# A change to a kernel

A Trainium2 kernel in Tile. Each change is traced through the code before it is run; then its result is given, and at the end why.

## The inputs

From the reference program:

~~~python
D_MODEL = 1024
BATCH = 1
SEQ = 1024
DEPTH = 1
RET_HEADS = 4
RET_DK = 256
RET_DV = 512
RET_CHUNK = 128
RET_QK_W = RET_HEADS * RET_DK
RET_V_W = RET_HEADS * RET_DV
ATT_GROUPS = ((128, 1), (512, 4), (2048, 16))
N_ATT_GROUPS = len(ATT_GROUPS)
ATT_HEADS_PER_GROUP = 4
ATT_HEAD_DIM = 128
ATT_GROUP_W = ATT_HEADS_PER_GROUP * ATT_HEAD_DIM
N_ATT_HEADS = N_ATT_GROUPS * ATT_HEADS_PER_GROUP
REL_BUCKETS = 32
REL_MAX_DIST = 2048
D_FF = 4 * D_MODEL
N_BRANCHES = 2
RMS_EPS = 1e-6
GN_EPS = 1e-5
ROPE_BASE = 10000.0
IN_SIZES = ([RET_QK_W, RET_QK_W, RET_V_W, RET_V_W]
            + [ATT_GROUP_W] * (3 * N_ATT_GROUPS)
            + [D_MODEL] * N_BRANCHES)
IN_COLS = sum(IN_SIZES)
IN_OFFSETS = [sum(IN_SIZES[:i + 1]) for i in range(len(IN_SIZES) - 1)]
kernel_name = "hybrid_retention_dilated_attn_block"
_drawn_inputs = setup_inputs
def setup_inputs(seed: int = 0) -> dict:
    key = jax.random.key(seed)
    ks = jax.random.split(key, 18)
    nrm = jax.random.normal
    f32 = jnp.float32
    return {
        "x": nrm(ks[0], (BATCH, SEQ, D_MODEL), f32),
        "c": nrm(ks[1], (BATCH, D_MODEL), f32),
        "w_ada": nrm(ks[2], (DEPTH, D_MODEL, 6 * D_MODEL), f32) * D_MODEL ** -0.5,
        "b_ada": nrm(ks[3], (DEPTH, 6 * D_MODEL), f32) * 0.02,
        "norm1_g": 1.0 + 0.02 * nrm(ks[4], (DEPTH, D_MODEL), f32),
        "w_in": nrm(ks[5], (DEPTH, D_MODEL, IN_COLS), f32) * D_MODEL ** -0.5,
        "rel_bias": nrm(ks[6], (REL_BUCKETS, N_ATT_HEADS), f32) * 0.5,
        "ret_gn_g": 1.0 + 0.02 * nrm(ks[7], (DEPTH, RET_V_W), f32),
        "ret_gn_b": 0.02 * nrm(ks[8], (DEPTH, RET_V_W), f32),
        "w_ret_out": nrm(ks[9], (DEPTH, RET_V_W, D_MODEL), f32) * RET_V_W ** -0.5,
        "w_att_out": nrm(ks[10], (DEPTH, ATT_GROUP_W, D_MODEL), f32) * ATT_GROUP_W ** -0.5,
        "w_o": nrm(ks[11], (DEPTH, D_MODEL, D_MODEL), f32) * D_MODEL ** -0.5,
        "norm2_g": 1.0 + 0.02 * nrm(ks[12], (DEPTH, D_MODEL), f32),
        "w_ff1": nrm(ks[13], (DEPTH, D_MODEL, D_FF), f32) * D_MODEL ** -0.5,
        "w_ff2": nrm(ks[14], (DEPTH, D_FF, D_MODEL), f32) * D_FF ** -0.5,
        "norm_f_g": 1.0 + 0.02 * nrm(ks[15], (D_MODEL,), f32),
    }
def setup_inputs(seed=0):
    import zlib
    import numpy as np
    out = dict(_drawn_inputs(seed))
    spreads = {}
    factors = {'norm1_g': 5.291,
     'ret_gn_g': 21.418,
     'ret_gn_b': 21.525,
     'norm2_g': 13.749,
     'norm_f_g': 21.063,
     'rel_bias': 14.762}
    for name, (base, spread) in spreads.items():
        noise = np.random.default_rng([zlib.crc32(name.encode()), seed]).standard_normal(out[name].shape)
        drawn = base * np.exp(spread * noise) if base else spread * noise
        out[name] = __import__('jax').numpy.asarray(drawn.astype(out[name].dtype))
    for name, factor in factors.items():
        out[name] = (out[name] * factor).astype(out[name].dtype)
    return out
~~~

## The kernel

This version passes the check below. Parts that the changes do not touch are left out, as marked.

~~~python
import itertools
import math
from contextlib import ExitStack
import numpy as np
import concourse.bass as bass
import concourse.tile as tile
from concourse import mybir
from concourse._compat import with_exitstack
F32 = mybir.dt.float32
F32R = mybir.dt.float32r
AF = mybir.ActivationFunctionType
ALU = mybir.AluOpType
AX = mybir.AxisListType
P = 128
D = 1024
S = 1024
NK = D // P
H = 4
C = 128
NC = S // C
DV = 512
DFF = 4096
NEG = -1e30
RMS_EPS = 1e-6
GN_EPS = 1e-5
QSCALE = 128 ** -0.5
GROUPS = ((128, 1), (512, 4), (2048, 16))
COVER = ((0, 1, 2, 3), (4, 5, 6), (9,))
GATES = tuple(i for i in range(16) if not any(i in c for c in COVER))
# ... lines 30 to 37 stand in the diff
VC_N1 = 0
VC_N2 = 8
VC_NF = 16
VC_BADA = 24
VC_GNG = 72
VC_GNB = 88
VC_W = 104
class Steps:
# ... lines 46 to 49 left out
    def mark(self):
        self.marks.append(sum(len(loads) for loads, _, _ in self.steps))
    def add(self, body, loads=(), manual=False):
        self.steps.append((list(loads), body, manual))
    def run(self, pre):
        nc = self.nc
        flat = [ld for loads, _, _ in self.steps for ld in loads]
        raws = {}
        state = {"issued": 0, "used": 0, "hold": len(flat)}
        def issue(hold=None):
            state["hold"] = hold or state["hold"]
            while state["issued"] < min(state["hold"], state["used"] + self.depth):
                i = state["issued"]
                raw = self.pool.tile([P, 1024], F32, tag="raw", name=f"raw{i}")
                src = flat[i][0]
# ... lines 65 to 67 left out
        results = [[] for _ in self.steps]
        def weights_of(s):
            return sum(getattr(p, "weight", False) for _, p in self.steps[s][0])
        def prepare(s, room, only=False):
# ... lines 72 to 74 left out
            while len(results[s]) < len(loads):
# ... lines 76 to 80 left out
                elif only:
# ... lines 82 to 84 left out
                results[s].append(prep(raws.pop(state["used"])))
                state["used"] += 1
                issue()
        pre(issue, lambda room: prepare(0, room), self.marks + [len(flat)])
        for s, (loads, body, manual) in enumerate(self.steps):
# ... lines 90 to 92 left out
            if manual:
                body(lambda room=3 - mine, only=False: prepare(s + 1, room, only), *args)
            else:
                room = 3 - max(mine, 1)
                for t in (s + 1, s + 2):
                    if t < len(self.steps) and self.steps[t][2] and not self.steps[t][0]:
                        break
                    if t < len(self.steps) and room > 0:
                        done = sum(getattr(p, "weight", False) for _, p in self.steps[t][0][:len(results[t])])
# ... lines 102 to 107 left out
def block_kernel(ctx, tc, io, stop=None, dbg=None):
    nc = tc.nc
    ctx.enter_context(tc.manual_schedule())
    def fv(t):
        return t.bitcast(F32)
    dram = ctx.enter_context(tc.tile_pool(name="dram", bufs=1, space=bass.MemoryType.DRAM))
    cst = ctx.enter_context(tc.tile_pool(name="cst", bufs=1))
# ... lines 115 to 126 left out
    def ps_mm(name):
        return PS["p"].tile([P, 2, 512], F32, tag="mm", bufs=2, name=name)
    def ps_s(name, shape=(P, 512)):
        return PS["p"].tile(list(shape), F32, tag="s", bufs=PS["n"], name=name)
    vec = cst.tile([P, VC_W], F32, name="vec")
    ct = cst.tile([P, CS_W], F32, name="ct")
    mods = cst.tile([P, 48], F32, name="mods")
# ... lines 134 to 140 stand in the diff
    gnv = gnt[:, :32], gnt[:, 32:]
    ident = ct[:, CS_ID:CS_ID + P]
    ones = ct[:, CS_ONE:CS_ONE + 1]
    mhalf = ct[:, CS_MH:CS_MH + 8]
    SH1, SC1, G1, SH2, SC2, G2 = (8 * i for i in range(6))
    steps = Steps(nc, wraw, 3)
    def split_w(raw):
        hi = whl.tile([P, 1024], F32R, tag="wh", name=raw.name + "h")
        lo = whl.tile([P, 1024], F32R, tag="wl", name=raw.name + "l")
        nc.scalar.copy(hi, raw)
# ... lines 151 to 153 left out
    def mm3(outs, w, xs, first, last, skip=False):
        wh, wl = w
        for o, (xh, xl) in zip(outs, xs):
            nc.tensor.matmul(o, wl, xh, start=first, stop=False, skip_group_check=skip)
        for o, (xh, xl) in zip(outs, xs):
            nc.tensor.matmul(o, wh, xl, start=False, stop=False, skip_group_check=skip)
        for o, (xh, xl) in zip(outs, xs):
            nc.tensor.matmul(o, wh, xh, start=False, stop=last, skip_group_check=skip)
# ... lines 162 to 166 left out
    class Blocks:
# ... lines 168 to 172 left out
        def prep(self, *items):
            for q, n in items:
# ... lines 175 to 186 left out
                kind = self.slots.pop(0)
                t = self.place(kind, f"{self.name}w{q}{n}")
                nc.scalar.copy(t[:, :512], src)
# ... lines 190 to 192 left out
        def flush(self):
            if self.low:
                _, _, t, src = self.low
                self.low = None
                nc.vector.tensor_sub(t[:, 512:], src, fv(t[:, :512]))
        def mm(self, q, n, ms=range(4)):
# ... lines 199 to 202 left out
            if ps[bank] is None:
                ps[bank] = ps_s(f"{self.name}p{q}{bank}")
            t, kind = self.w[q, n]
            for m in ms:
                mm3([ps[bank]], (t[:, m * P:m * P + P], t[:, 512 + m * P:512 + m * P + P]), [self.x[OPERAND[n], m]],
                    m == 0 and n not in ("12", "s4", "22"), m == 3, True)
            if ms[-1] == 3 and self.kept(kind):
                self.slots.append(kind)
        def post(self, q, n):
            a, d, b, c = self.ps[q]
            if n == "11":
                self.t[q] = self.temps(f"{self.name}t{q}")
                nc.scalar.copy(self.t[q][0], a)
# ... lines 216 to 221 left out
            elif n == "12":
                self.out(q, "11", a)
            elif n == "22":
                self.out(q, "21", c, u)
            elif n == "s4":
                self.out(q, "12", u, d)
        def run(self, items, sums, before=lambda q, n: None, after=lambda q, n: None, ahead=()):
            items_ahead = lambda i: i + 1 < len(items) and items[i + 1][1] in ahead
            for i, (q, n) in enumerate(items):
# ... lines 231 to 233 left out
                    self.post(q, n)
                while sums and len(self.slots) > 1:
                    self.prep(sums.pop(0))
                if not items_ahead(i):
                    self.flush()
                if n not in ahead:
                    self.post(q, n)
# ... lines 241 to 246 stand in the diff
    hl = [hpool.tile([P, S], F32R, name=f"hl{k}") for k in range(NK)]
    def halves(h, l):
        return [(h[:, :512], l[:, :512]), (h[:, 512:], l[:, 512:])]
    hx = [halves(hh[k], hl[k]) for k in range(NK)]
    decay = right0.tile([P, H * C], F32, name="decay")
    cs = right0.tile([P, 2, S], F32, name="cossin")
    x_ctx = ExitStack()
# ... lines 254 to 261 left out
    bias_d = [[dram.tile([P, 384], F32, name=f"biasd{g}_{a}") for a in range(4)] for g in range(3)]
    early = {}
    def early_load(k):
        for i in (SC1 + k, SH1 + k):
            early[i] = x4(f"em{i}")
            nc.sync.dma_start(early[i], io["w_ada"][i])
        nc.sync.dma_start(xt[k], io["xT"][k])
    def rstd_rows(acc, name, pool, meanwhile=None):
        nb = acc.shape[1] // P
        ss = ps_s(name + "ss")
        for b in range(nb):
# ... lines 273 to 275 left out
        return rstd_of(ss[:, :nb], name, pool)
    def rstd_of(ss, name, pool):
        nb = ss.shape[1]
        rs = pool.tile([P, 8], F32, tag="rs", bufs=2, name=name + "rs")
        nc.vector.tensor_scalar(rs[:, :nb], ss, 1.0 / D, RMS_EPS, op0=ALU.mult, op1=ALU.add)
        nc.gpsimd.tensor_tensor(rs[:, :nb], rs[:, :nb], mhalf[:, :nb], op=ALU.pow)
        return rs
    def rstd_bcast(rs, b0, nb, name):
        rb = ps_s(name + "rb")
        for b in range(nb):
            nc.tensor.matmul(rb[:, b * P:(b + 1) * P], rs[:, b0 + b:b0 + b + 1].to_broadcast([P, P]),
                             ident, start=True, stop=True)
        return rb[:, :nb * P]
# ... lines 289 to 295 left out
    def startup(issue, prepare, limits):
# ... lines 297 to 301 left out
        nc.sync.dma_start(crow, io["c"])
        xn = [x4(f"xn{b}") for b in range(NC)]
        for b in range(NC):
            nc.sync.dma_start(xn[b], io["x"][b])
            if b == 1:
                nc.sync.dma_start(rel[:32], io["rel_bias"])
                for g in range(3):
                    nc.sync.dma_start(bias_cut(onehot, g)[:33], io["onehot"][:, 384 * g:384 * g + 384])
# ... lines 310 to 351 left out
    def mod_prep(i):
        def prep(raw):
            nc.vector.scalar_tensor_tensor(raw, raw, 1.0, cb, op0=ALU.mult, op1=ALU.mult,
                                           accum_out=mods[:, i:i + 1])
            nc.vector.tensor_add(mods[:, i:i + 1], mods[:, i:i + 1], vec[:, VC_BADA + i:VC_BADA + i + 1])
        return prep
    def mod_load(i):
        return io["w_ada"][i], mod_prep(i)
    def h1_mods(k):
        sh = mods[:, SH1 + k:SH1 + k + 1]
# ... lines 362 to 382 left out
        for i, _ in enumerate(gen):
# ... lines 384 to 387 left out
        for _ in gen:
# ... lines 389 to 391 left out
        for i, _ in enumerate(main):
# ... lines 393 to 398 left out
    R = {}
    def open_ret():
        x_ctx.close()
        R["p"] = ret_ctx.enter_context(tc.tile_pool(name="ret", bufs=1, reuse_waits="tile"))
        R["state"] = R["p"].tile([P, 2, DV], F32, name="state")
        R["sh"] = R["p"].tile([P, 2, DV], F32R, name="stateh")
        R["sl"] = R["p"].tile([P, 2, DV], F32R, name="statel")
    def etile(name, dt=F32):
        return R["p"].tile([P, 1024], dt, tag="E", bufs=12, name=name)
# ... lines 408 to 432 left out
    def dma_sum(out, x, y):
        flat = lambda t: t.rearrange("p a b -> p (a b)").rearrange("p (a b) -> p a b", b=2048)
        nc.gpsimd.dma_start(flat(out), flat(x))
        nc.gpsimd.dma_start(flat(out), flat(y), accum_op=ALU.add, max_dma_last_dim=8192)
# ... lines 437 to 446 left out
    hd = {}
    NG = H * NC
    qk_d = [dram.tile([P, 4, S], F32, name=f"qkd{h}") for h in range(H)]
    v_d = [dram.tile([P, NC, 2, DV], F32, name=f"vd{h}") for h in range(H)]
    def fetch(i):
        h, c = divmod(i, NC)
        if i > 1:
            hd["qk", i] = R["p"].tile([P, 4, C], F32, tag="qk", bufs=4, name=f"qk{h}{c}")
# ... lines 455 to 465 left out
        hd["v", i] = v
        nc.sync.dma_start(fv(v), v_d[h][:, c])
    def flat(ps):
        return ps.rearrange("p a b -> p (a b)")
    def jit_qk(i):
        src = hd["qk", i]
        if i > 1:
            t = R["p"].tile([P, 2, 4, C], F32R, tag="j", bufs=2, name=f"j{i}")
# ... lines 474 to 476 left out
        nc.scalar.copy(t[:, 0], src)
        nc.gpsimd.tensor_sub(t[:, 1], src, fv(t[:, 0]))
        hd["j", i] = t
    def s_kt(i):
        p = R["p"]
        g = i
        h, c = divmod(g, NC)
        t = hd["j", g]
        ps = ps_s(f"sT{h}{c}")
        for i in range(2):
            nc.tensor.matmul(ps[:, :2 * C], t[:, 0, 2 + i, :], t[:, :, i, :], start=i == 0, stop=False,
                             skip_group_check=True)
            nc.tensor.matmul(ps[:, :C], t[:, 1, 2 + i, :], t[:, 0, i, :], start=False, stop=i == 1,
                             skip_group_check=True)
        pk = ps_s(f"kT{h}{c}", (P, 2, P)) if c < NC - 1 else None
        if pk is not None:
            for i in range(2):
                nc.tensor.transpose(pk[:, i, :], hd["qk", g][:, 2 + i], ident)
        sm = p.tile([P, C], F32, tag="sm", bufs=1, name=f"sm{h}{c}")
        smh = p.tile([P, C], F32R, tag="smh", bufs=2, name=f"smh{h}{c}")
        sml = p.tile([P, C], F32R, tag="sml", bufs=2, name=f"sml{h}{c}")
        nc.scalar.copy(sm, ps[:, :C])
        nc.vector.tensor_add(sm, sm, ps[:, C:2 * C])
        nc.vector.tensor_mul(sm, sm, decay[:, h * C:(h + 1) * C])
        nc.scalar.copy(smh, sm)
        nc.vector.tensor_sub(sml, sm, fv(smh))
        hd["s", g] = (smh, sml)
        if pk is not None:
            kd = ct[:, CS_KDEC + h:CS_KDEC + h + 1]
            kh = p.tile([P, 2, P], F32R, tag="kh", bufs=1, name=f"kh{h}{c}")
            kl = p.tile([P, 2, P], F32R, tag="kl", bufs=1, name=f"kl{h}{c}")
            nc.scalar.mul(kh, pk, kd)
            nc.vector.scalar_tensor_tensor(flat(kl), flat(pk), kd, fv(flat(kh)), op0=ALU.mult, op1=ALU.subtract)
            hd["k", g] = (kh, kl)
    def on_T(h, c):
        po = ps_s(f"oT{h}{c}", (P, 4, P))
        on = hd["o", h, c]
        if c == 0:
            hd["on", h] = [etile(f"on{h}{e}") for e in range(4)]
        for e in range(4):
            nc.tensor.transpose(po[:, e, :], on[:, e * P:(e + 1) * P], ident)
        for e in range(4):
            nc.scalar.copy(hd["on", h][e][:, c * C:(c + 1) * C], po[:, e, :])
    def u_final(h, es=range(4)):
        for e in es:
            i = h * 4 + e
            t = hd["on", h][e]
            for hf in range(2):
                neg = 16 if hf == i % 2 else 0
                b = t[:, 512 * hf:512 * hf + 512]
                nc.scalar.activation(b, b, AF.Identity, scale=gnv[0][:, neg + i:neg + i + 1],
# ... lines 528 to 533 stand in the diff
        if g + 3 < NG:
            fetch(g + 3)
        if c % 4 == 0:
            hd["rgw"] = w
            hd["rgp"] = ps_mm(f"rg{h}{c}")
        if c in (4, 5):
            hd["srg", h, c - 2] = etile(f"srg{h}{c - 2}")
            nc.sync.dma_start(hd["srg", h, c - 2], srg_d[h][c - 4])
        ks = range(2 * (c % 4), 2 * (c % 4) + 2)
        if g == 0:
# ... lines 544 to 564 stand in the diff
        po = ps_s(f"o{h}{c}")
        if c > 0:
            t = hd["j", g]
            for i in range(2):
# ... lines 569 to 577 stand in the diff
            on_T(*divmod(g - 1, NC))
        if g > 0:
            proj_mm(hd["rgp"], hd["rgw"], ks[1:])
        bn = p.tile([P, 6], F32, tag="bn", bufs=2, name=f"bn{h}{c}")
        ba = p.tile([P, 2], F32, tag="ba", bufs=2, name=f"ba{h}{c}")
# ... lines 583 to 594 stand in the diff
        if h > 0 and c < 4:
            u_final(h - 1, (c,))
    def wsplit(ap):
        return ap, split_w
    va_d = [dram.tile([S, 512], F32, name=f"vad{g}") for g in range(3)]
    aq_d = {(p, g, a): dram.tile([P, S], F32, name=f"aqd{p}{g}{a}") for p in range(2) for g in range(3) for a in range(2)}
    h12_d = [dram.tile([P, 2, 512], F32, name=f"h12d{m}") for m in range(4)]
    av = {}
    def av_k(g, k, w):
        ws = slice((k % 2) * 512, (k % 2) * 512 + 512)
        if k == 0:
            av[g] = [ps_s(f"av{g}{c}") for c in range(NC)]
# ... lines 607 to 612 left out
        for group in groups:
            for c in range(NC):
                for x, j in group:
                    nc.tensor.matmul(av[g][c], x[k][:, c * C:(c + 1) * C], w[j][:, ws], start=k == 0 and (x, j) == parts[0],
                                     stop=k == NK - 1 and (x, j) == parts[2], skip_group_check=True)
        for c in range(NC) if k == NK - 1 else ():
            if c % 2 == 0:
                t = x4(f"avo{g}{c}")
            o = t[:, DV * (c % 2):DV * (c % 2) + DV]
            nc.scalar.copy(o, av[g][c])
            nc.sync.dma_start(va_d[g][c * C:(c + 1) * C], o)
    def split_first(raw):
        hi = whl.tile([P, 1024], F32R, tag="wh", name=raw.name + "h")
        lo = whl.tile([P, 1024], F32R, tag="wl", name=raw.name + "l")
        nc.scalar.copy(hi, raw)
        first["lows"].append(lambda: nc.vector.tensor_sub(lo, raw, fv(hi)))
        return hi, lo
    split_first.weight = True
    def av_first(kk):
        def body(ahead, w):
            for k in (2 * kk, 2 * kk + 1):
                if k == 0:
                    for j, rb in enumerate(first["rb"]):
                        nc.scalar.copy(rb1[:, 512 * j:512 * j + 512], rb)
                if k % 2 == 0:
                    ahead(1)
                if k + 1 < NK:
                    h1_mods(k + 1)
                    h1_scale(k + 1)
                    if first["lows"]:
                        first["lows"].pop(0)()
# ... lines 644 to 646 left out
                    elif k + 2 < NK:
# ... lines 648 to 671 left out
    def sums_of_h(name):
        low = None
        for m in range(4):
# ... lines 675 to 677 left out
            sh = mods[:, SH1 + k:SH1 + k + 1]
# ... lines 679 to 699 left out
    def av_step(g, kk):
        def body(w):
            if (g, kk) == (1, 0):
# ... lines 703 to 705 left out
                sh = mods[:, SH1:SH1 + NK].rearrange("p (m j) -> p m j", j=2)
# ... lines 707 to 725 left out
    PAIRS = [{"r": r_pairs, "a": a_pairs, "g": g_pairs, "s": s_pairs}[i].pop(0) for i in "rsrarsrarsrarsraggagga"]
# ... lines 727 to 729 left out
        pair = PAIRS[q]
# ... lines 731 to 747 left out
        pair = PAIRS[q]
# ... lines 749 to 775 left out
    def rotate(q):
        _, t, h = PAIRS[q]
# ... lines 778 to 791 left out
    def queries_keys(ahead):
        sums_of_h("t4")
        for _ in range(4):
# ... lines 795 to 804 left out
        def after(q, n):
# ... lines 806 to 809 left out
            if n == ORDER[-1] and PAIRS[q][0] == "r":
                while turns:
                    drain(turns.pop())
# ... lines 813 to 819 left out
        while turns:
            drain(turns.pop())
        values(ahead)
    VPLAN = {"11": ("11", 1, "a"), "12": ("21", 1, "b"), "s1": ("t1", 1, "c"), "s2": ("t2", -1, "a"),
             "s3": ("t3", -1, "a"), "22": ("t4", -1, "a"), "s4": ("22", 1, "c")}
    VSEQ = [(hp, n) for hp in range(2) for n in VPLAN]
# ... lines 826 to 829 left out
    def v_load(i):
        hp, n = VSEQ[i]
# ... lines 832 to 834 left out
    def v_w(i, j):
        lo, hi, sign = V["w", i, j], v_place(i, "h", j), float(VPLAN[VSEQ[i][1]][1])
        nc.scalar.activation(hi, fv(lo), AF.Copy, scale=sign)
        V["w", i, j] = hi, lo
        V["low", i, j] = lo, hi, sign
    def v_low(i, j):
        lo, hi, sign = V.pop(("low", i, j))
        if sign > 0:
            nc.vector.tensor_sub(lo, fv(lo), fv(hi))
        else:
            nc.vector.scalar_tensor_tensor(lo, fv(lo), -1.0, fv(hi), op0=ALU.mult, op1=ALU.subtract)
    def v_mm(i, p):
        hp, n = VSEQ[i]
        x, _, bank = VPLAN[n]
        new = n in ("11", "12", "s1")
        if new:
            V["ps", bank, p] = ps_s(f"v{bank}{hp}{p}")
        for m in range(4):
            xh, xl = (t[:, p * P:p * P + P] for t in XA[x, m])
            wh, wl = (t[:, 512 * (m % 2):512 * (m % 2) + 512] for t in V["w", i, m // 2])
            mm3([V["ps", bank, p]], (xh, xl), [(wh, wl)], new and m == 0, m == 3, True)
    def v_post(i, p):
        hp, n = VSEQ[i]
# ... lines 858 to 861 left out
        if n in ("11", "s2"):
            nc.scalar.copy(r1, ps)
# ... lines 864 to 868 left out
        if n != "s4" and i > len(VSEQ) - 4:
            t = x4(f"vo{i}{p}", F32R).rearrange("p (a b) -> p a b", a=2)
        elif n != "s4":
            t = wraw.tile([P, 2, DV], F32R, tag="raw", name=f"vo{i}{p}")
        if n == "22":
            nc.scalar.mul(t[:, 0], ps, -1.0)
            nc.vector.scalar_tensor_tensor(t[:, 1], ps, -1.0, fv(t[:, 0]), op0=ALU.mult, op1=ALU.subtract)
        else:
            src, dst = {"12": (r1, r1), "s3": (r2, r2), "s4": (r1, r2)}[n]
            (nc.vector.tensor_sub if n == "s3" else nc.vector.tensor_add)(dst, src, ps)
            nc.scalar.copy(t[:, 0], dst)
# ... lines 880 to 885 stand in the diff
            v_low(0, j)
# ... lines 887 to 892 stand in the diff
                    v_post(*V["post"].pop())
                V["post"].append((i, p))
                if p < 2 and i < last:
                    v_w(i + 1, p)
                    if p:
# ... lines 898 to 903 stand in the diff
                    first["release"]()
                if i == last - 1 and p in (1, 2):
                    jit_qk(p - 1)
                if i == last - 1 and p == 3:
                    ahead(2)
                if i == last and p == 0:
# ... lines 910 to 912 left out
        v_post(*V["post"].pop())
# ... lines 914 to 916 left out
        s_kt(0)
        banks(False)
    for kk in range(4):
        steps.add(av_first(kk), [(io["w_av"][kk], split_first)], manual=True)
    for g in (1, 2):
        for kk in range(4):
# ... lines 923 to 935 stand in the diff
    def open_att():
        ret_ctx.close()
        r0.close()
        A["r1"] = right_ctx.enter_context(tc.tile_pool(name="right1", bufs=1, side="right", reuse_waits="tile"))
        A["p"] = att_ctx.enter_context(tc.tile_pool(name="att", bufs=1, reuse_waits="tile"))
    def ring(name, dt=F32R):
# ... lines 942 to 956 left out
    def by_blocks(ps, g):
        v = flat(ps)
# ... lines 959 to 974 left out
    def bias_load(pair):
        bt = A["p"].tile([P, 1280], F32, tag="bias", name=f"bias{pair}")
        A["bias"] = bt
# ... lines 978 to 988 left out
    def bias_of(g, a, full):
        bt = A["bias"]
# ... lines 991 to 994 left out
    def q_prep(pair, g, a):
        def prep(raw):
            hi, lo = ring(f"qh{pair}{g}{a}"), ring(f"ql{pair}{g}{a}")
            nc.scalar.mul(hi, raw, QSCALE)
            nc.vector.scalar_tensor_tensor(lo, raw, QSCALE, fv(hi), op0=ALU.mult, op1=ALU.subtract)
            A["q", g, a] = (hi, lo)
        return prep
# ... lines 1002 to 1007 left out
    def scores_gen(pair, g, a):
        p = A["p"]
        (qh, ql), (kh, kl) = A["q", g, a], A["k", g, a]
        t = p.tile([P, GW[g]], F32, tag=f"P{g}", bufs=2, name=f"P{pair}{g}{a}")
        A["P", g, a] = t
        for bank in SB[g]:
# ... lines 1014 to 1023 left out
            if all(x[1] == n for x in cols):
# ... lines 1025 to 1032 left out
                nb = len(bank)
# ... lines 1034 to 1039 left out
    def scores_end(pair, g, a):
        p, t, st = A["p"], A["P", g, a], A["st"]
        if g == 0:
            nc.vector.reduce_max(st[:, g, 0:1, a], t[:, 0:128], axis=AX.X)
            nc.vector.reduce_max(st[:, g, 1:8, a], t[:, 128:].rearrange("p (b x) -> p b x", b=7), axis=AX.X)
        elif g == 1:
            tv = t.rearrange("p (r x) -> p r x", r=4)
            sv = st[:, g].rearrange("p (r n) x -> p r n x", n=2)
            nc.vector.reduce_max(sv[:, :, 0, a], tv[:, :, 0:128], axis=AX.X)
            nc.vector.reduce_max(sv[:, :, 1, a], tv[:, :, 128:384], axis=AX.X)
        else:
            nc.vector.reduce_max(st[:, g, :, a], t.rearrange("p (b x) -> p b x", b=8), axis=AX.X)
        ng = p.tile([P, 8], F32, tag="ng", bufs=2, name=f"ng{pair}{g}{a}")
        nc.vector.tensor_scalar_mul(ng, st[:, g, :, a], -1.0)
        for blk in range(8):
            v = pslice(g, t, blk)[0]
            nc.scalar.activation(v, v, AF.Exp, bias=ng[:, blk:blk + 1], accum_out=st[:, g, blk, 2 + a:3 + a])
    def v_rows(pair, g, j):
# ... lines 1058 to 1060 left out
        elif g == 1:
# ... lines 1062 to 1069 left out
    def v_fetch(pair, g):
        for j in range(2):
            lo = A["l", g, j] = v_tile(pair, g, j, "vl")
            nc.sync.dma_start(fv(lo).rearrange("p (a b) -> p a b", a=4), v_rows(pair, g, j))
    def v_split(pair, g):
        for j in range(2):
            lo = A["l", g, j]
            hi = v_tile(pair, g, j, "vh")
            nc.scalar.copy(hi, fv(lo))
# ... lines 1079 to 1085 left out
    def natural(t, g, x):
        if g == 0:
            ap = [[x, P], [P * x, 8], [1, x]]
        elif g == 1:
# ... lines 1090 to 1095 left out
    def stats_out(pair, g):
        if g == 1:
            A["stn"] = A["p"].tile([P, 3, 8, 4], F32, tag="stn", name=f"stn{pair}")
        d = dram.tile([S, 4], F32, name=f"std{pair}{g}")
        nc.sync.dma_start(natural(d, g, 4), blocks(A["st"][:, g], g))
        nc.sync.dma_start(A["stn"][:, g], natural(d, 0, 4))
    def weights(pair):
        p, st = A["p"], A["st"]
# ... lines 1104 to 1109 stand in the diff
        for g in range(3):
# ... lines 1111 to 1120 stand in the diff
        A["w", 0] = wt[:, 0]
        ds = [dram.tile([S, 2], F32, name=f"wtd{pair}{g}") for g in (1, 2)]
        for g in (1, 2):
            nc.sync.dma_start(natural(ds[g - 1], 0, 2), wt[:, g])
        for g in (1, 2):
            nc.sync.dma_start(blocks(wg[:, g - 1], g), natural(ds[g - 1], g, 2))
            A["w", g] = wg[:, g - 1]
# ... lines 1128 to 1142 left out
    def pv_tr(pair, g, a, bank):
        p, t = A["p"], A["P", g, a]
        pt = ps_s(f"pt{pair}{g}{a}{bank[0]}")
        for i, (q, half, k) in enumerate(bank):
# ... lines 1147 to 1150 left out
        nc.scalar.copy(ph[:, :n], pt[:, :n])
        nc.vector.tensor_sub(pl[:, :n], pt[:, :n], fv(ph[:, :n]))
        return ph, pl
    def pv_mm(g, a, bank, pt, acc, seen):
        ph, pl = pt
        runs = []
        for i, (q, half, k) in enumerate(bank):
            if runs and runs[-1][2] == k and q == runs[-1][1] + runs[-1][3] and q % 4 != 0:
                runs[-1][3] += 1
            else:
                runs.append([i, q, k, 1])
        for i, q, k, n in runs:
            cs = slice(i * 128, (i + n) * 128)
# ... lines 1164 to 1168 left out
            nc.tensor.matmul(o, v[1], ph[:, cs], start=first, stop=False, skip_group_check=True)
            nc.tensor.matmul(o, v[0], pl[:, cs], start=False, stop=False, skip_group_check=True)
            nc.tensor.matmul(o, v[0], ph[:, cs], start=False, stop=True, skip_group_check=True)
    def pv_end(pair, g, a, acc):
        f = flat(acc)
        sumt = A["P", 0, a][:, :1024]
        if g == 0:
            nc.scalar.copy(sumt, f)
# ... lines 1177 to 1180 left out
        if g == 2:
# ... lines 1182 to 1184 left out
            nc.scalar.copy(ah, sumt)
            nc.vector.tensor_sub(al, sumt, fv(ah))
            A["att", h] = (ah, al)
    def pv(pair, *groups):
# ... lines 1189 to 1191 left out
        def mm(g, a, bank, pt):
            if (g, a) not in accs:
                accs[g, a] = (ps_mm(f"pv{pair}{g}{a}"), set())
# ... lines 1195 to 1199 left out
        for item in items:
            if item[2] is PT[item[0]][0]:
                del A["scaled", item[0], item[1]]
            queue.append((*item, pv_tr(pair, *item)))
            yield item is items[2]
            if len(queue) == 3:
                yield mm(*queue.pop(0))
# ... lines 1207 to 1219 left out
    combos = [(g, a) for g in (1, 2, 0) for a in range(2)]
    def att_step(pair, i):
        g, a = combos[i]
        def body(*args):
            ps = ps_mm(f"ak{pair}{i}")
            gen = proj_gen(ps, args[-1])
            if i == len(combos) - 1:
                v_fetch(pair, 0)
            if i > 0:
                last = combos[i - 1]
                weave(gen, NK, scores_gen(pair, *last), len(SB[last[0]]), lag=2)
            elif pair == 0:
# ... lines 1232 to 1237 stand in the diff
                result_sums()
                open_att()
                args[0](3)
            else:
                weave_pv(at(gen, 0, lambda: v_split(0, 2)), NK - 1, 0, 2)
            if i == 0:
                A["st"] = A["p"].tile([P, 3, 8, 4], F32, tag="st", name=f"st{pair}")
                bias_load(pair)
            k_split(pair, g, a, ps)
            if i > 0:
                scores_end(pair, *last)
                if last[1] == 1:
                    stats_out(pair, last[0])
        return body
    def cover_step(pair, n):
        i = COVER[pair][n]
        def body(*args):
            ps = ps_mm(f"gate0{i}")
            gen = proj_gen(ps, args[-1])
            if n == 0:
                v_fetch(pair, 1)
                weave(gen, 6, scores_gen(pair, *combos[-1]), len(SB[0]), lag=2, rest=False)
                drain(gen)
                scores_end(pair, *combos[-1])
# ... lines 1262 to 1264 left out
            elif n == 1:
                drain(at(gen, 4, lambda: v_split(pair, 0)))
            elif n == 2:
# ... lines 1268 to 1275 left out
                t = A["r1"].tile([P, S], F32, tag="att", bufs=8, name=f"g0{i}s")
            else:
                t = ring(f"g0{i}s", F32)
            nc.scalar.activation(t, flat(ps), AF.Sigmoid)
            nc.sync.dma_start(gate_d[i], t)
        return body
    for pair in range(2):
# ... lines 1283 to 1290 stand in the diff
            steps.add(cover_step(pair, n), more + [wsplit(io["w_gate"][len(COVER[0]) * pair + n])], manual=n == 2)
    G = {}
    gate_ctx = ExitStack()
    mh_ctx = ExitStack()
    def gate_step(w):
        ps = ps_mm("gate9")
# ... lines 1297 to 1302 left out
        nc.scalar.activation(t, flat(ps), AF.Sigmoid)
# ... lines 1304 to 1310 left out
    steps.add(gate_step, [wsplit(io["w_gate"][len(COVER[0] + COVER[1])])])
    def open_mh():
        hpool_ctx.close()
        G["mh"] = mh_ctx.enter_context(tc.tile_pool(name="mh", bufs=1, reuse_waits="tile"))
        nc.vector.scalar_tensor_tensor(a2, mods[:, SC2:SC2 + NK], 1.0, vec[:, VC_N2:VC_N2 + NK],
                                       op0=ALU.add, op1=ALU.mult)
        G["mp"] = mh_ctx.enter_context(tc.tile_pool(name="mp", bufs=1, reuse_waits="tile"))
        sh = mods[:, SH2:SH2 + NK].rearrange("p (m j) -> p m j", j=2)
        nc.vector.tensor_sub(dsh, sh[:, :, 0], sh[:, :, 1])
    def mh(name):
        return G["mh"].tile([P, 512], F32R, tag="mh", bufs=32, name=name)
    def k4_mm(ps, w, f, xs, ks=range(4)):
        for k in ks:
            mm3(ps if isinstance(ps, list) else [ps[:, 0, :], ps[:, 1, :]], wk(w, 4 * f + k), xs[k], k == 0, k == 3)
    def att_out_step(j):
        def body(w):
# ... lines 1327 to 1330 left out
            pss = [ps_mm(f"ao{j}{f}") for f in range(2)]
# ... lines 1332 to 1342 left out
            for f in range(2):
# ... lines 1344 to 1346 left out
                nc.vector.tensor_mul(m, m, flat(ps))
# ... lines 1348 to 1351 left out
    Q = {"ps": {}, "post": [], "last": [], "todo": []}
# ... lines 1353 to 1496 left out
    steps.add(ret_out, manual=True)
# ... lines 1498 to 1619 left out
    def x_split(name, m, src, pool, tag, bufs, k=None):
# ... lines 1621 to 1629 left out
        sh = mods[:, SH2 + k:SH2 + k + 1]
        nc.scalar.activation(hi, src, AF.Identity, bias=sh)
# ... lines 1632 to 1801 left out
        _, bank, (r, t), sign = PLAN[SEQ[i][1]]
# ... lines 1803 to 1934 left out
    steps.add(ff1, manual=True)
    steps.add(ff2_blocks, manual=True)
    behind = []
    for c in range(2 * NS, 7):
        for j in range(4):
            steps.add(ff2(c, j), [wsplit(io["w_ff2"][4 * (c - 2 * NS) + j])] + behind)
            behind = [(a_d[4 * c + 4 + j], a_prep(4 * c + 4 + j))]
    for r in range(3):
        for j in range(4):
            steps.add(ff2_last(r, j), behind + [(io["w_ff2"][28 - 8 * NS + j], last_prep(j))] if r == 0 else [])
# ... lines 1945 to 1950 left out
def _cols(w):
    k, n = w.shape
    return np.ascontiguousarray(w.reshape(k // P, P, n // P, P).transpose(2, 1, 0, 3)).reshape(n // P, P, -1)
def _pairs(w):
    k, n = w.shape
    t = w.reshape(k // 256, 2, P, n // 256, 2, P).transpose(3, 4, 2, 1, 0, 5)
    return np.ascontiguousarray(t).reshape(n // P, P, -1)
def _k4(w):
    k = w.shape[0]
    t = w.reshape(k // 512, 4, P, 4, 2, P).transpose(0, 3, 2, 4, 1, 5)
    return np.ascontiguousarray(t).reshape(k // 512 * 4, P, 1024)
def _quads(w):
    k = w.shape[0]
    t = w.reshape(k // 1024, 4, 2, P, 2, 2, 2, P).transpose(0, 6, 2, 4, 3, 5, 1, 7)
    return np.ascontiguousarray(t).reshape(-1, P, 1024)
def _blocks(w):
    t = _quads(w).reshape(2, 4, 2, P, 1024).transpose(1, 3, 0, 2, 4)
    return np.ascontiguousarray(t.reshape(4, P, 4, 1024).transpose(0, 2, 1, 3))
def _vblocks(w):
    t = w.reshape(4, 2, P, 2, 2, 512).transpose(4, 1, 2, 3, 0, 5)
    return np.ascontiguousarray(t.reshape(4, P, 4, 1024).transpose(0, 2, 1, 3))
def _vcols(w, width):
# ... lines 1973 to 1975 left out
    return np.ascontiguousarray(t).reshape(n * (NK // kk), P, 1024)
def _vec(v):
    return np.asarray(v).reshape(-1, P).T
def _constants():
    f = np.float32
    half = 128
    inv = (f(10000.0) ** (-np.arange(half, dtype=f) / f(half))).astype(f)
    ang = inv[:, None] * np.arange(S, dtype=f)[None, :]
    cossin = np.stack([np.cos(ang), np.sin(ang)], axis=1).astype(f)
    cst = np.zeros((P, CS_W), f)
    decay = np.zeros((P, H * C), f)
    cst[:, CS_ID:CS_ID + P] = np.eye(P, dtype=f)
    i = np.arange(C, dtype=np.float64)
    for h in range(H):
        lg = math.log(GAMMA[h])
# ... lines 1991 to 1998 stand in the diff
        large = 16 + (np.log(np.maximum(d, 1).astype(f) / f(16)) / f(math.log(2048 / 16)) * f(16)).astype(np.int32)
        return np.where(d < 16, d, np.minimum(large, 31))
    onehot = np.zeros((33, 3, 384), f)
    y = np.arange(384)
    m = 255 - y
    for g, (win, dil) in enumerate(GROUPS):
        if g < 2:
            ok, dist = (m >= 0) & (m <= 128), np.clip(m, 0, 128) * dil
        else:
            ok, dist = (m >= 0) & (m <= 127) & (m % 2 == 0), np.clip(m, 0, 127) // 2 * dil
        onehot[bucket(dist), g, y] = 1.0
        onehot[32, g, ~ok] = NEG
    return {"cossin": cossin, "cst": cst, "decay": decay, "onehot": onehot.reshape(33, -1)}
def pack(x, c, w_ada, b_ada, norm1_g, w_in, rel_bias, ret_gn_g, ret_gn_b,
         w_ret_out, w_att_out, w_o, norm2_g, w_ff1, w_ff2, norm_f_g):
    A = np.asarray
# ... lines 2015 to 2017 left out
    gates = lambda js: np.concatenate([w[:, 10752 + P * j:10752 + P * j + P] for j in js], axis=1)
    a = {
        "xT": np.ascontiguousarray(A(x)[0].T).reshape(NK, P, S),
        "c": A(c).reshape(1, D),
        "x": A(x)[0].reshape(NC, P, D),
        "w_ada": np.ascontiguousarray(A(w_ada)[0].T).reshape(48, P, D),
        "vec": np.ascontiguousarray(np.concatenate(
# ... lines 2025 to 2046 left out
def kernel(**inputs):
# ... lines 2048 to 2051 left out
    arrays, io = {}, {}
    for name, a in packed.items():
        arrays[f"in_{name}_dram"] = a
        io[name] = nc.dram_tensor(f"in_{name}_dram", a.shape, mybir.dt.from_np(a.dtype), kind="ExternalInput").ap()
    io["out"] = nc.dram_tensor("out_0_dram", (NK, P, S), F32, kind="ExternalOutput").ap()
    with tile.TileContext(nc) as tc:
        block_kernel(tc, io)
# ... lines 2059 to 2061 left out
~~~

## The check

Each version is built for the chip and then run in the instruction-level simulator with its race detector on. The run must end, and the outputs must be finite and agree with the reference within bounds. A version can fail by a data race, a semaphore race, a deadlock, NaN or inf, wrong values, a read of memory that it has not written, or a refusal by the build. The simulator fills memory that was never written with NaN and refuses most reads of bytes that still belong to an earlier tile. Tile gives a tile its slot at its first write; tiles of one tag take their slots in the order in which the code first writes them, while other ready work may be reordered; a deadlock over slots is found when the kernel is built.

## Change 1, to the kernel above

~~~diff
--- before.py
+++ after.py
@@ -30,8 +30,7 @@
 GAMMA = [1.0 - 2.0 ** (-5.0 - h) for h in range(H)]
 CS_ID = 0
 CS_KDEC = 128
-CS_QD = 132
-CS_QD2 = 136
+CS_EPS = 132
 CS_ONE = 140
 CS_MH = 141
 CS_W = 149
@@ -134,7 +133,6 @@
     a1 = cst.tile([P, NK], F32, name="a1")
     a2 = cst.tile([P, NK], F32, name="a2")
     dsh = cst.tile([P, NK // 2], F32, name="dsh")
-    cb = cst.tile([P, 1024], F32, name="cb")
     pad = cst.tile([P, 2 * NK], F32, name="ng2")
     ng2 = pad[:, :NK]
     gnt = cst.tile([P, 64], F32, name="gnt")
@@ -241,6 +239,7 @@
                 after(q, n)
     r0 = ExitStack()
     right0 = r0.enter_context(tc.tile_pool(name="right0", bufs=1, side="right"))
+    cb = right0.tile([P, 1024], F32, name="cb")
     hpool_ctx = ExitStack()
     hpool = hpool_ctx.enter_context(tc.tile_pool(name="hpool", bufs=1))
     hh = [hpool.tile([P, S], F32R, name=f"hh{k}") for k in range(NK)]
@@ -528,6 +527,14 @@
                                      bias=gnv[1][:, neg + i:neg + i + 1])
             nc.vector.tensor_mul(t, t, hd["srg", h, e])
             nc.sync.dma_start(y_d[:, 2 * (i % 2):2 * (i % 2) + 2, i // 2], t.rearrange("p (t x) -> p t x", t=2))
+    def normed(g):
+        h, c = divmod(g, NC)
+        po, ba, gr = hd["o", h, c]
+        nb = R["p"].tile([P, 1], F32, tag="nb", bufs=2, name=f"nb{h}{c}")
+        nc.vector.scalar_tensor_tensor(nb, ba[:, 0:1], -1.0, gr, op0=ALU.mult, op1=ALU.mult)
+        on = R["p"].tile([P, DV], F32, tag="on", bufs=1, name=f"onm{h}{c}")
+        nc.scalar.activation(on, po, AF.Identity, scale=gr, bias=nb)
+        hd["o", h, c] = on
     def chunk(h, c, ahead, w=None):
         p = R["p"]
         g = NC * h + c
@@ -544,21 +551,20 @@
             proj_mm(hd["rgp"], hd["rgw"], ks)
         vh, vl = hd["v", g][:, 0], hd["v", g][:, 1]
         st, sh, sl = R["state"], R["sh"], R["sl"]
-        kvs = []
         if c < NC - 1:
             kh, kl = hd["k", g]
+            kv = ps_mm(f"kv{h}{c}")
             for i in range(2):
-                kv = ps_s(f"kv{h}{c}{i}")
-                mm3([kv], (kh[:, i, :], kl[:, i, :]), [(vh, vl)], True, True)
-                kvs.append(kv)
+                mm3([kv[:, i]], (kh[:, i, :], kl[:, i, :]), [(vh, vl)], True, True)
         if g > 0:
             proj_mm(hd["rgp"], hd["rgw"], ks[:1])
-        for i, kv in enumerate(kvs):
-            if c == 0:
-                nc.vector.tensor_copy(st[:, i, :], kv)
-            else:
-                nc.vector.scalar_tensor_tensor(st[:, i, :], st[:, i, :], float(GAMMA[h] ** C), kv,
-                                               op0=ALU.mult, op1=ALU.add)
+        if c == 0:
+            nc.vector.tensor_copy(flat(st), flat(kv))
+        elif c < NC - 1:
+            nc.vector.scalar_tensor_tensor(flat(st), flat(st), float(GAMMA[h] ** C), flat(kv),
+                                           op0=ALU.mult, op1=ALU.add)
+        if g > 0:
+            normed(g - 1)
         ahead(2)
         if g + 1 < NG:
             s_kt(g + 1)
@@ -569,9 +575,8 @@
                 mm3([po], (t[:, 0, i, :], t[:, 1, i, :]), [(sh[:, i, :], sl[:, i, :])], i == 0, False)
         mm3([po], hd["s", g], [(vh, vl)], c == 0, True)
         if c < NC - 1:
-            for i in range(2):
-                nc.scalar.copy(sh[:, i, :], st[:, i, :])
-                nc.vector.tensor_sub(sl[:, i, :], st[:, i, :], fv(sh[:, i, :]))
+            nc.scalar.copy(flat(sh), flat(st))
+            nc.vector.tensor_sub(flat(sl), flat(st), fv(flat(sh)))
         if g + 2 < NG:
             jit_qk(g + 2)
         if g > 0:
@@ -583,12 +588,9 @@
         gr = p.tile([P, 1], F32, tag="gr", bufs=2, name=f"gr{h}{c}")
         nc.vector.bn_stats(bn, po)
         nc.vector.bn_aggr(ba, bn)
-        nc.vector.tensor_scalar(gr, ba[:, 1:2], ct[:, CS_QD2 + h:CS_QD2 + h + 1], GN_EPS, op0=ALU.mult, op1=ALU.add)
+        nc.vector.tensor_add(gr, ba[:, 1:2], ct[:, CS_EPS + h:CS_EPS + h + 1])
         nc.gpsimd.tensor_tensor(gr, gr, mhalf[:, 0:1], op=ALU.pow)
-        nc.vector.tensor_mul(gr, gr, ct[:, CS_QD + h:CS_QD + h + 1])
-        on = p.tile([P, DV], F32, tag="on", bufs=1, name=f"onm{h}{c}")
-        nc.vector.tensor_scalar(on, po, ba[:, 0:1], gr, op0=ALU.subtract, op1=ALU.mult)
-        hd["o", h, c] = on
+        hd["o", h, c] = po, ba, gr
         if c % 4 == 3:
             hd["srg", h, c // 4] = etile(f"srg{h}{c // 4}")
             nc.scalar.activation(hd["srg", h, c // 4], flat(hd["rgp"]), AF.Silu)
@@ -880,6 +882,13 @@
             nc.vector.tensor_sub(t[:, 1], dst, fv(t[:, 0]))
         blk = {"12": "11", "s4": "12", "s3": "22", "22": "21"}[n]
         nc.sync.dma_start(v_d[2 * hp + int(blk[0]) - 1][:, p + 4 * (int(blk[1]) - 1)], fv(t))
+    later_mods = [G1 + k for k in range(NK)] + [SH2 + k for k in range(NK)] + \
+                 [SC2 + k for k in range(NK)] + [G2 + k for k in range(NK)]
+    def v_mod(i):
+        t, j = cs[:, i % 2], VMODS[i]
+        nc.vector.scalar_tensor_tensor(t, t, 1.0, cb, op0=ALU.mult, op1=ALU.mult, accum_out=mods[:, j:j + 1])
+        nc.vector.tensor_add(mods[:, j:j + 1], mods[:, j:j + 1], vec[:, VC_BADA + j:VC_BADA + j + 1])
+    VMODS = [later_mods.pop(0) for _ in range(14)]
     def values(ahead):
         last = len(VSEQ) - 1
         for j in range(2):
@@ -887,6 +896,7 @@
         for i, (hp, n) in enumerate(VSEQ):
             if i + 2 <= last:
                 v_load(i + 2)
+            nc.sync.dma_start(cs[:, i % 2], io["w_ada"][VMODS[i]])
             for p in range(4):
                 v_mm(i, p)
                 if V["post"]:
@@ -898,6 +908,8 @@
                         v_low(i + 1, 0)
                 if p == 2 and i < last:
                     v_low(i + 1, 1)
+                if p == 3 and i > 0:
+                    v_mod(i - 1)
                 if i == last - 2 and p == 2:
                     fetch(0)
                 if i == last - 2 and p == 3:
@@ -923,13 +935,11 @@
             steps.add(av_step(g, kk), [(io["w_av"][4 * g + kk], split_first if (g, kk) == (1, 0) else split_w)])
     steps.mark()
     steps.add(queries_keys, manual=True)
-    later_mods = [G1 + k for k in range(NK)] + [SH2 + k for k in range(NK)] + \
-                 [SC2 + k for k in range(NK)] + [G2 + k for k in range(NK)]
     for h in range(H):
         for c in range(NC):
             steps.add((lambda h, c: lambda ahead, *w: chunk(h, c, ahead, *w))(h, c),
                       ([wsplit(io["w_rg"][2 * h + c // 4])] if c % 4 == 0 else []) +
-                      ([mod_load(later_mods.pop(0))] if c in (2, 5, 7) else []), manual=True)
+                      ([mod_load(later_mods.pop(0))] if c in ((1, 2, 3, 5, 6) if h < 2 else (1, 3, 5, 6)) else []), manual=True)
     A = {}
     att_ctx = ExitStack()
     right_ctx = ExitStack()
@@ -1104,6 +1114,8 @@
         stn = [st[:, 0], A["stn"][:, 1], A["stn"][:, 2]]
         mx = p.tile([P, 8, 2], F32, tag="mx", name=f"mx{pair}")
         wt = p.tile([P, 3, 8, 2], F32, tag="wt", name=f"wt{pair}")
+        pr = p.tile([P, 3, 8, 2], F32, tag="pr", name=f"pr{pair}")
+        sm = p.tile([P, 8, 2], F32, tag="ssum", name=f"ssum{pair}")
         wg = p.tile([P, 2, 8, 2], F32, tag="wg", name=f"wg{pair}")
         nc.vector.tensor_max(mx, stn[0][:, :, 0:2], stn[1][:, :, 0:2])
         nc.vector.tensor_max(mx, mx, stn[2][:, :, 0:2])
@@ -1111,10 +1123,9 @@
             nc.vector.tensor_sub(wt[:, g], stn[g][:, :, 0:2], mx)
         nc.scalar.activation(wt, wt, AF.Exp)
         for g in range(3):
-            nc.vector.tensor_mul(stn[g][:, :, 2:4], wt[:, g], stn[g][:, :, 2:4])
-        sm = mx
-        nc.vector.tensor_add(sm, stn[0][:, :, 2:4], stn[1][:, :, 2:4])
-        nc.vector.tensor_add(sm, sm, stn[2][:, :, 2:4])
+            nc.vector.tensor_mul(pr[:, g], wt[:, g], stn[g][:, :, 2:4])
+        nc.vector.tensor_add(sm, pr[:, 0], pr[:, 1])
+        nc.vector.tensor_add(sm, sm, pr[:, 2])
         nc.vector.reciprocal(sm, sm)
         for g in range(3):
             nc.vector.tensor_mul(wt[:, g], wt[:, g], sm)
@@ -1232,6 +1243,7 @@
                 args[0](1, True)
                 for _ in range(4):
                     next(gen)
+                normed(NG - 1)
                 on_T(H - 1, NC - 1)
                 drain(gen)
                 u_final(H - 1)
@@ -1283,8 +1295,7 @@
         for i, (g, a) in enumerate(combos):
             steps.add(att_step(pair, i),
                       [wsplit(io["w_ak"][g * 4 + 2 * pair + a])] +
-                      ([(aq_d[pair, *combos[i - 1]], q_prep(pair, *combos[i - 1]))] if i > 0 else []) +
-                      [mod_load(later_mods.pop(0)) for _ in range(2 if i > 0 else 0)],
+                      ([(aq_d[pair, *combos[i - 1]], q_prep(pair, *combos[i - 1]))] if i > 0 else []),
                       manual=i == pair == 0)
         for n in range(len(COVER[pair])):
             more = [(aq_d[pair, *combos[-1]], q_prep(pair, *combos[-1]))] if n == 0 else []
@@ -1991,8 +2002,7 @@
         decay[:, h * C:(h + 1) * C] = \
             np.where(i[None, :] >= i[:, None], np.exp(-lg * (i[:, None] + 1)), 0.0) / 16.0
         cst[:, CS_KDEC + h] = np.exp(lg * (C - 1 - i)) / 16.0
-        cst[:, CS_QD + h] = np.exp(lg * (i + 1))
-        cst[:, CS_QD2 + h] = np.exp(2 * lg * (i + 1))
+        cst[:, CS_EPS + h] = GN_EPS * np.exp(-2 * lg * (i + 1))
     cst[:, CS_ONE] = 1.0
     cst[:, CS_MH:CS_MH + 8] = -0.5
     def bucket(d):
~~~

### Trace

1. The hunks in order.
- Constants: `CS_QD` and `CS_QD2` give way to `CS_EPS = 132` (columns 132 to 135 of `ct`).
- `cb` moves from pool `cst` to pool `right0`.
- New `normed(g)`: tag `nb` (bufs 2), tag `on` (bufs 1), a ScalarE read of PSUM tile `po`.
- `chunk`: `kv` becomes one `ps_mm` tile (tag `mm`, bufs 2) in place of two tag `s` tiles; the state update is flat; `normed(g - 1)` is called.
- `sh` and `sl` are split in one flat operation each.
- `gr` becomes a `tensor_add` and the pow; `hd["o", h, c]` holds `po, ba, gr`.
- `later_mods` moves up; `VMODS` takes 14 entries; `v_mod` uses `cs[:, i % 2]` and writes `mods[:, j]`.
- `values`: a DMA into `cs[:, i % 2]` on each trip, and `v_mod(i - 1)` at `p == 3`.
- The `mod_load` schedule of the chunk steps changes.
- `weights`: new tiles `pr` and `ssum`.
- `normed(NG - 1)` in `att_step`; `mod_load` leaves the attention steps.
- `_constants` fills `CS_EPS`.

2. Do the mod counts add up? `later_mods` has 32 entries: G1 = 16..23, SH2 = 24..31, SC2 = 32..39, G2 = 40..47. The old code popped 4·3 = 12 in chunks and 2·5·2 = 20 in attention, 32 in all. The new code pops 14 for `VMODS` and 2·5 + 2·4 = 18 in chunks, 32 in all. No pop meets an empty list. `VMODS` is [16..23, 24..29], so `VMODS[13]` = 29 = SH2 + 5.

3. Is `v_mod` called for all 14 entries? `VSEQ` has 2·7 = 14 entries, so `last` = 13. The only call in the diff is `if p == 3 and i > 0: v_mod(i - 1)`.
- Trip 0: DMA of row 16 into `cs[:, 0]`, no call.
- Trip 1: DMA of row 17 into `cs[:, 1]`, then `v_mod(0)` writes column 16.
- Trip 7: DMA of row 23 into `cs[:, 1]`, then `v_mod(6)` writes column 22.
- Trip 13: DMA of row 29 into `cs[:, 1]`, then `v_mod(12)` writes column 28.

After the loop stand `v_post(*V["post"].pop())`, lines 914 to 916, `s_kt(0)` and `banks(False)`. `v_mod` is a new name and no hunk touches that tail, so no `v_mod(13)` exists. Row 29 is loaded and never reduced.

4. Does anything else write `mods[:, 29]`? The chunk steps pop from 30 onward (30..47). The early loads are `for i in (SC1 + k, SH1 + k)`, columns 0..15. In the old code column 29 was the 14th pop, written by `mod_prep(29)` in an attention step, and that `mod_load` list is removed. Lines 310 to 351 of `startup` are left out; no printed line clears `mods`. On the printed lines column 29 has no writer.

5. Who reads it first? `open_mh` has `sh = mods[:, SH2:SH2 + NK].rearrange("p (m j) -> p m j", j=2)` and `nc.vector.tensor_sub(dsh, sh[:, :, 0], sh[:, :, 1])`. The second operand covers columns 25, 27, 29, 31. `x_split` reads `mods[:, SH2 + k:SH2 + k + 1]` as a bias too, column 29 at k = 5. `mods` lives in `cst`, the first SBUF pool opened, so no earlier tile owned those bytes; they are never written. This read happens on every schedule, and it precedes any NaN in `dsh[:, 2]`.

6. Is the reuse of `cs` ordered? `cs` is `[P, 2, S]` F32, so each half is `[128, 1024]`, the shape of a `w_ada` row block and of `cb`. The rotations are all emitted by the end of `while turns: drain(turns.pop())`, ahead of `values(ahead)`, so Tile's tracking puts the DMA behind those reads. Trip i + 1 overwrites half (i + 1) % 2 = (i − 1) % 2, and its DMA is emitted after `v_mod(i - 1)` of trip i, a tracked write after read. All operands are SBUF starting at partition 0, legal for VectorE.

7. Does `cb` outlive its readers? `r0.close()` is in `open_att`, called in `att_step(0, 0)`. The last `mod_load` is at h = 3, c = 6, prepared before that chunk's body. The attention steps carry none now, so `cb` has no reader after the close. Pools open at that stage: `cst` loses 4096 bytes per partition and `right0` gains 4096.

8. Does tag `mm` run out of slots? `rgp` is taken at c = 0 and c = 4 and is last read by the Silu at c = 3 and c = 7. `kv` is taken at c = 0..6 and read in the same chunk. At c = 3 the two live tiles are rg and kv3. At c = 4 kv4 is written first and takes kv3's slot, freed by the VectorE update of chunk 3; the new rg takes the old one's slot after the Silu, which is emitted in chunk 3. At g = 0 rg is written first, then kv. Two slots suffice. `kv[:, 0]` and `kv[:, 1]` are 512 fp32 each, one bank apiece, each with `start=True`. The flat read spans both banks; the Trainium skill, "Advanced Engine Details and Errata", states that trn2 can read several PSUM banks in one instruction. Only one tensor input is PSUM. At c = 7 neither branch reads `kv`.

9. Does the deferred `normed` hold? `po` of chunk g − 1 stays live into chunk g, one more tag `s` tile, while the two `kv` tiles leave that tag. In chunk g the order is `normed(g - 1)`, `sT`, `kT`, `po`, `oT`; the old `po` is freed by an activation emitted before these. The body of `banks` is left out, so the slot number is not formed. `ba` and `gr` have bufs 2 and are read before chunk g writes its own pair. Tag `on`: `normed(g - 1)` writes it and `on_T(g - 1)` reads it in the same chunk, before `normed(g)`. `normed(31)` precedes `on_T(3, 7)` and `open_att()`, so `R["p"]` is open. The ScalarE read of `po` depends on `gr`, which follows `bn_stats`, so the bank is not shared in time.

10. Is the arithmetic equal? Old: gr = qd·(var·qd² + eps)^−½ = (var + eps/qd²)^−½. New: `CS_EPS` = eps·exp(−2·lg·(i+1)) = eps/qd². `po·gr + nb` with nb = −mean·gr equals (po − mean)·gr. In `weights`, `pr` and `sm` are written in full before they are read, and give the same sums.

11. Weighing. One fault is certain on every schedule: column 29 of `mods` loses its writer, and `open_mh` reads it in the `tensor_sub` into `dsh`. No earlier fault was found in steps 6 to 10; the tag `s` count is the open point. The check lists a read of unwritten memory as its own failure, and that read comes before the NaN it would spread through `dsh` and the shift bias. The forecast is a read of never-written memory, with NaN in the output as the next likeliest report.

Verdict before the run: it reads memory that it has not written, or goes out of bounds (chance of passing: 3 in 100).

### Result

The version read memory that it had not written, or went out of bounds.

~~~text
RuntimeError: Attempt to read data for sbuf tensor mods_73 (id: 8) accessed memory that's partially uninitialized
~~~

## Trying a fix

Steps 3 to 5 found this fault. The tensor `mods` of the message (printed as mods_73) lacks column 29, `VMODS[13]`, though the message prints no column. The repair can supply `v_mod(13)`; after the loop in `values`, `cs` and `cb` are still allocated.

~~~diff
--- before.py
+++ after.py
@@ -927,4 +927,5 @@
         for g in (1, 2):
             fetch(g)
+        v_mod(last)
         s_kt(0)
         banks(False)
~~~

`last` is 13, so the call reduces row 29 from `cs[:, 1]` and adds its `b_ada` term, which completes the 14 early columns; the chunk steps supply 30 to 47. Its DMA was emitted at the head of trip 13, and `right0` closes only in `open_att`. No tile or slot is added. The risk is a later fault that the stopped run hid, such as in `weights` or in left-out readers; that weighs little, since `open_mh` comes late. Chance of passing: 90 in 100.

The patched version passed the check.

The run confirms that one call of `v_mod(last)` before `s_kt(0)` suffices in the simulator; the patched version was not run on a chip. The patch cures the fault: row 29, loaded before, is now reduced into its column. It keeps the whole change and adds no load or tile. The call could also stand directly after the loop in `values`. Its place against `banks(False)` was not tested alone.

## Why change 1 failed

The check refuses a read like this one, whose range includes bytes never written; that comes from the message. A `w_ada` row that is loaded gives nothing until its reduction writes a column. Before the change, `mod_load` tied each load to its own `mod_prep`, so no popped entry could lose its writer.

By the code, a chip would be harmed too: column `SH2 + 5` would supply stale SBUF contents as a shift.

The trace in hindsight. Step 3 decided it by running trip 13 and finding no `v_mod(13)`; step 4 showed that column 29 had no other printed writer. Steps 3 and 4 hold. Step 4 rested on the left-out part of `startup` not clearing `mods`, which the message and the pass after one added call bear out. Step 5 named `open_mh` as first reader with parts of the code left out; the message names no reader, so this stays likely. Step 6 rested on the left-out body of `rotate`, and step 9 on the left-out `banks`. The patched version keeps the `cs` reuse, the `mm` tag and the deferred `normed` unchanged and passes, so for this check none of them hid a second fault, and the open tag `s` count suffices. The trace named no second fault.

To carry over. When work popped from a list moves into a loop that consumes one trip behind its load, count the consuming calls as well as the pops, and check that the last entry has a writer. Here the pops summed to 32 while only 31 of those columns were written.
